# A change to a kernel

A Trainium2 kernel in Tile for eight cores. Each change is traced through the code before it is run; then its result is given, and at the end why.

## The inputs

From the reference program:

~~~python
D_MODEL = 1024
BATCH = 1
SEQ = 512
DEPTH = 1
N_MOD = 6
GLA_HEADS = 4
GLA_DK = D_MODEL // 2
GLA_DV = D_MODEL
GLA_HEAD_K = GLA_DK // GLA_HEADS
GLA_HEAD_V = GLA_DV // GLA_HEADS
GLA_LOWRANK = 16
GLA_TAU = 16.0
GLA_CHUNK = 64
DIL_PATTERNS = ((128, 1), (512, 4), (2048, 16))
DIL_GROUPS = len(DIL_PATTERNS)
DIL_HEADS_PER_GROUP = 8
DIL_HEAD_DIM = 64
DIL_HEADS = DIL_GROUPS * DIL_HEADS_PER_GROUP
DIL_WIDTH = DIL_HEADS * DIL_HEAD_DIM
DIL_OUT = DIL_HEADS_PER_GROUP * DIL_HEAD_DIM
DIL_BLOCK = 128
REL_BUCKETS = 32
REL_MAX_DIST = 2048
IN_SPLITS = (GLA_DK, GLA_DK, GLA_DV, GLA_DV, GLA_LOWRANK, DIL_WIDTH, DIL_WIDTH, DIL_WIDTH, D_MODEL, D_MODEL)
IN_COLS = sum(IN_SPLITS)
MOE_GROUPS = 4
MOE_EXPERTS = 8
MOE_TOPK = 2
MOE_FF = D_MODEL // 2
LN_EPS = 1e-5
kernel_name = "hybrid_gla_dilated_attn_hmoe_deepnorm"
~~~

The reference program's inputs, by name, type and shape, before any split over the cores:

~~~text
x: bfloat16 [1, 512, 1024]
c: bfloat16 [1, 1024]
rel_bias: bfloat16 [32, 24]
w_ada: bfloat16 [1, 1024, 6144]
b_ada: bfloat16 [1, 6144]
w_in: bfloat16 [1, 1024, 9744]
w_gla_gate: bfloat16 [1, 16, 512]
b_gla_gate: bfloat16 [1, 512]
gla_norm: bfloat16 [1, 1024]
w_proj_gla: bfloat16 [1, 1024, 1024]
w_proj_attn: bfloat16 [1, 512, 1024]
w_out: bfloat16 [1, 1024, 1024]
ln1_g: bfloat16 [1, 1024]
ln1_b: bfloat16 [1, 1024]
w_router_group: bfloat16 [1, 1024, 4]
b_router_group: bfloat16 [1, 4]
w_router_expert: bfloat16 [1, 1024, 32]
b_router_expert: bfloat16 [1, 32]
w_exp_gate: bfloat16 [1, 4, 8, 1024, 512]
w_exp_up: bfloat16 [1, 4, 8, 1024, 512]
w_exp_down: bfloat16 [1, 4, 8, 512, 1024]
ln2_g: bfloat16 [1, 1024]
ln2_b: bfloat16 [1, 1024]
~~~

## The kernel

This version passes the check below. Parts that the changes do not touch are left out, as marked.

~~~python
import math
import ml_dtypes
import numpy as np
import concourse.bass as bass
from concourse import mybir
from concourse.kernels.custom_comms import mesh
ALL = ("core_a", "core_b", "hbm")
GROUP = [list(range(8))]
BF, F16, F32, F32R = mybir.dt.bfloat16, mybir.dt.float16, mybir.dt.float32, mybir.dt.float32r
ACT = mybir.ActivationFunctionType
ALU = mybir.AluOpType
NEG = -1.0e30
ALPHA = 2.0 ** 0.25
EPS = 1e-5
# ... lines 15 to 29 left out
def _bias_onehot():
    oh = np.zeros((33, 1536), np.float32)
# ... lines 32 to 39 left out
def _consts():
# ... lines 41 to 44 left out
    causal = (i[:, None] <= i[None, :]).astype(np.float32)
    pair = 0.5 * ((i[:, None] % 64) == (i[None, :] % 64))
    iota = np.broadcast_to(i[None, :], (128, 128))
    return np.concatenate([ident, anti, tri, causal, pair, iota], 1).astype(ml_dtypes.bfloat16)
def kernel(tc, ins, outs):
    nc = tc.nc
    v, s, g, pe, sp = nc.vector, nc.scalar, nc.gpsimd, nc.tensor, nc.sync
    cst_d = nc.inline_tensor(_consts(), name="cst_d")
    oh_d = nc.inline_tensor(_bias_onehot(), name="oh_d")
    vec_d = nc.dram_tensor("vec_d", [1536], BF)
    pid = sp.partition_id()
    par = v.partition_id() % 2
    def after(dma, inst):
        tc.add_manual_dep(dma.ins, inst.ins.name, mybir.DependencyInfo(mybir.DependencyClass.Sync, mybir.DependencyReason.DATA), reason="pace the load")
    W = tc.sbuf_pool(name="wts", bufs=1)
    with W as wp:
        cst = wp.tile([128, 768], BF, name="cst")
        c1 = wp.tile([128, 1], BF, name="c1")
        b48 = wp.tile([48, 128], BF, name="b48")
        ng8 = wp.tile([8, 128], BF, name="ng8")
        early = tc.sbuf_pool(name="early", bufs=1)
        ep = early.__enter__()
        x_sb = ep.tile([128, 4, 1024], BF, name="x_sb", tag="A8")
        xT = ep.tile([128, 8, 512], BF, name="xT", tag="B8")
        uT = ep.tile([128, 8, 512], F16, name="uT")
        wtpool = tc.sbuf_pool(name="wtp", bufs=1, side="right")
        wt_ = wtpool.__enter__()
        WT = {n: wt_.tile([128, 8, m], BF, name=n) for n, m in (("w_q2l", 128), ("w_q", 128), ("w_k", 128), ("w_v", 256), ("w_q01", 128), ("w_k01", 128), ("w_k2", 64), ("w_vd", 192), ("w_r", 128), ("w_ga", 128), ("w_gd", 128))}
        wada2 = wt_.tile([128, 4096], BF, name="wada2")
        yg = ep.tile([128, 512], F16, name="yg")
        ya = ep.tile([64, 512], F16, name="ya")
        lrx = ep.tile([32, 512], F16, name="lrx")
        wgt = ep.tile([32, 128], BF, name="wgt")
        Hk = ep.tile([128, 520], BF, name="Hk")
        Hk12 = ep.tile([128, 2, 128], BF, name="Hk12")
        pool0 = tc.sbuf_pool(name="e0", bufs=1)
        e0 = pool0.__enter__()
        wada = e0.tile([128, 2048], BF, name="wada")
        sp.dma_start(out=c1[:], in_=ins["c"].rearrange("o (p f) -> p (o f)", f=1))
        for i in range(2):
            sp.dma_start(out=wada[:, 1024 * i:1024 * i + 1024], in_=ins["w_ada"][0][:, 1024 * i:1024 * i + 1024])
        sp.dma_start(out=cst[:], in_=cst_d[:, :])
        sp.dma_start(out=b48[:], in_=ins["b_ada"][0, :].rearrange("(a b) -> a b", b=128))
        xv = ins["x"][0].rearrange("(t p) d -> p t d", p=128)
        for i in range(4):
            sp.dma_start(out=x_sb[:, i:i + 1], in_=xv[:, i:i + 1])
        win = ins["w_in"][0]
        h128 = (pid // 2) * 128
        def load_cols(dst, off, n):
            return sp.dma_start(out=dst, in_=win[:, bass.ds(off, n)].rearrange("(k p) c -> p k c", p=128))
        Z_Q, Z_K, Z_V, Z_R, Z_LR, Z_QD, Z_KD, Z_VD, Z_GA, Z_GD = 0, 512, 1024, 2048, 3072, 3088, 4624, 6160, 7696, 8720
        w_q2l = WT["w_q2l"]
        g.memset(w_q2l[:, :, 16:64], 0.0)
        load_cols(w_q2l[:, :, 64:128], Z_QD + 1024 + pid * 64, 64)
        sp.dma_start(out=w_q2l[:, :, 0:16], in_=win[:, Z_LR:Z_LR + 16].rearrange("(k p) c -> p k c", p=128))
        sp.dma_start(out=wgt[0:16, :], in_=ins["w_gla_gate"][0][:, bass.ds(h128, 128)])
        sp.dma_start(out=wgt[16:17, :], in_=ins["b_gla_gate"][:, bass.ds(h128, 128)])
# ... lines 102 to 109 stand in the diff
        xo = wp.tile([128, 512], BF, name="xo")
        lnp = {nm: wp.tile([128, 512], BF, name=nm) for nm in ("ln1_g", "ln1_b", "ln2_g", "ln2_b")}
        wrb = wp.tile([128, 8, 36], BF, name="wrb")
        brb = wp.tile([1, 36], BF, name="brb")
# ... lines 114 to 160 stand in the diff
        id32 = wp.tile([128, 128], F32, name="id32")
        v.tensor_copy(id32[:], ident)
        tri16 = wp.tile([128, 128], F16, name="tri16")
        g.tensor_copy(tri16[:], cst[:, 256:384])
        pair32 = wp.tile([128, 128], F32, name="pair32")
        g.tensor_copy(pair32[:], cst[:, 512:640])
        causal = cst[:, 384:512]
        iota = cst[:, 640:768]
        al_hi = float(np.float16(ALPHA))
        aHi = wp.tile([128, 128], F16, name="aHi")
        g.tensor_scalar_mul(aHi[:], ident, al_hi)
        aLo = wp.tile([128, 128], F16, name="aLo")
        g.tensor_scalar_mul(aLo[:], ident, ALPHA - al_hi)
        id32r = wp.tile([128, 128], F32R, name="id32r")
        g.tensor_copy(id32r[:], ident)
        ones16 = wp.tile([128, 128], F16, name="ones16")
        g.memset(ones16[:], 1.0)
        mhalf = wp.tile([128, 4], F32, name="mhalf")
        g.memset(mhalf[:], -0.5)
        mods = wp.tile([128, 48], F32, name="mods")
        md = mods[:]
        with tc.psum_pool(name="ps0", bufs=1) as ps0:
            th1 = wp.tile([128, 1], F32, name="th1")
            s.activation(th1[:], c1[:], ACT.Tanh, scale=0.5)
            v.tensor_scalar(th1[:], th1[:], 0.5, 0.5, op0=ALU.mult, op1=ALU.add)
            cT = wp.tile([128, 1], F16, name="cT")
            v.tensor_tensor(cT[:], th1[:], c1[:], op=ALU.mult)
            mps = ps0.tile([128, 16], F32, name="mps")
# ... lines 189 to 195 stand in the diff
            pe.transpose(bps[:], b48[:], ident[0:48, 0:48])
            bT = wp.tile([128, 48], F32, name="bT")
            v.tensor_copy(bT[:], bps[:])
            v.tensor_scalar_add(bT[:, 8:16], bT[:, 8:16], 1.0)
            v.tensor_scalar_add(bT[:, 32:40], bT[:, 32:40], 1.0)
            for kk in range(4):
                xp = ps0.tile([128, 2, 4, 128], BF, name="xp", bufs=2)
                for k2 in range(2):
                    for t in range(4):
                        pe.transpose(xp[:, k2, t], x_sb[:, t, (kk * 2 + k2) * 128:(kk * 2 + k2 + 1) * 128], ident)
# ... lines 206 to 231 stand in the diff
            def zT(wt, m):
                p = mm()
                for k in range(8):
                    pe.matmul(p[0:m, :], lhsT=wt[:, k, 0:m], rhs=uT[:, k], start=k == 0, stop=k == 7)
                return p
            g.memset(lrx[:], 1.0)
            q2T = ep.tile([128, 512], F16, name="q2T")
            p = zT(w_q2l, 128)
            v.tensor_copy(lrx[0:16, :], p[0:16, :])
            s.mul(q2T[64:128, :], p[64:128, :], 0.125)
            ph = mm()
            pe.matmul(ph[:], lhsT=wgt[0:17, :], rhs=lrx[0:17, :], start=True, stop=True)
            ab = ep.tile([128, 512], F32, name="ab")
            s.activation(ab[:], ph[:], ACT.Abs)
            s.activation(ab[:], ab[:], ACT.Exp, scale=-1.0)
            s.activation(ab[:], ab[:], ACT.Ln, bias=1.0)
            lg = ep.tile([128, 512], F32, name="lg")
            v.scalar_tensor_tensor(lg[:], in0=ph[:], scalar=0.0, in1=ab[:], op0=ALU.min, op1=ALU.subtract)
# ... lines 250 to 253 left out
            v.tensor_tensor_scan(Bt[:, 1:513], ones5[:].broadcast_to([128, 512]), lg[:], 0.0, ALU.mult, ALU.add)
# ... lines 255 to 258 left out
            dC = ep.tile([128, 4, 2, 64], F32, name="dC")
            d0 = ep.tile([128, 4, 128], F32, name="d0")
            dL = ep.tile([128, 4, 128], F32, name="dL")
            v.tensor_tensor(dAB[:].rearrange("p c h t -> p (c h) t"), Bt[:, 1:513].rearrange("p (c t) -> p c t", c=8),
                            Bt[:, 1:513].rearrange("p (c t) -> p c t", c=8)[:, :, 31:32].broadcast_to([128, 8, 64]), op=ALU.subtract)
            g.tensor_tensor(dC[:].rearrange("p c h t -> p c (h t)"), B3, B3[:, :, 63:64].broadcast_to([128, 4, 128]), op=ALU.subtract)
            v.tensor_tensor(d0[:], B3, B0[:, :, 0:1].broadcast_to([128, 4, 128]), op=ALU.subtract)
            g.tensor_tensor(dL[:], B3, B3[:, :, 127:128].broadcast_to([128, 4, 128]), op=ALU.subtract)
            dec = ep.tile([128, 4], F32, name="dec")
            s.activation(dec[:], d0[:, :, 127], ACT.Exp, scale=1.0 / 16)
# ... lines 269 to 274 left out
            s.activation(eQC[:], dC[:, :, 1], ACT.Exp, scale=1.0 / 16)
            s.activation(eKC[:], dC[:, :, 0], ACT.Exp, scale=-1.0 / 16)
# ... lines 277 to 280 left out
            p = zT(w_q, 128)
            s.mul(qf[:].rearrange("p c h t -> p (c h t)"), p[:], 128.0 ** -0.5)
            p = zT(w_k, 128)
            v.tensor_copy(kf[:].rearrange("p c h t -> p (c h t)"), p[:])
            vf = ep.tile([128, 4, 256], F32R, name="vf")
            for t in range(4):
                p = mm()
                for k in range(8):
                    pe.matmul(p[:, 0:256], lhsT=uT[:, k, t * 128:(t + 1) * 128], rhs=w_v[:, k], start=k == 0, stop=k == 7)
                (s.copy if t % 2 else v.tensor_copy)(vf[:, t], p[:, 0:256])
# ... lines 291 to 301 stand in the diff
            Kl = ep.tile([128, 4, 128], F32, name="Kl", tag="lg")
            v.tensor_tensor(Qd[:], qf[:], eQ[:], op=ALU.mult)
            v.tensor_tensor(KA[:, :, 0], kf[:, :, 0], eK[:, :, 0], op=ALU.mult)
            g.tensor_tensor(KB[:, :, 1], kf[:, :, 1], eK[:, :, 1], op=ALU.mult)
            v.tensor_tensor(QC[:], qf[:, :, 1], eQC[:], op=ALU.mult)
# ... lines 307 to 346 stand in the diff
            p = zT(w_q01, 128)
            s.mul(q01[:], p[:], 0.125)
            p = zT(w_k01, 128)
            v.tensor_copy(k01[:], p[:])
            p = mm()
            for k in range(8):
                pe.matmul(p[64:128, :], lhsT=w_k2[:, k], rhs=uT[:, k], start=k == 0, stop=k == 7)
            s.copy(k2T[64:128, :], p[64:128, :])
            vd = ep.tile([128, 4, 192], F16, name="vd")
            uR = uT[:].rearrange("p k (l r) -> p k r l", r=4)
            for r in range(4):
                p = mm()
                for k in range(8):
                    pe.matmul(p[:, 0:192], lhsT=uR[:, k, r], rhs=w_vd[:, k], start=k == 0, stop=k == 7)
                (s.copy if r % 2 else v.tensor_copy)(vd[:, r], p[:, 0:192])
# ... lines 362 to 382 stand in the diff
                pe.matmul(sc[:, 512:640], lhsT=anti, rhs=Hk12[:, 0], start=True, stop=False)
                pe.matmul(sc[:, 512:640], lhsT=qR01[64:128, r], rhs=kR01[64:128, r], start=False, stop=True)
                pe.matmul(sc[:, 640:768], lhsT=anti, rhs=Hk12[:, 1], start=True, stop=False)
                pe.matmul(sc[:, 640:768], lhsT=qR2[64:128, r], rhs=kR2[64:128, r], start=False, stop=True)
                nm = ep.tile([128, 1], F32, name="nm", bufs=2)
                v.tensor_reduce(nm[:], sc[:], axis=mybir.AxisListType.X, op=ALU.max, negate=True)
                P = ep.tile([128, 768], F16, name="P", bufs=2)
                den = ep.tile([128, 1], F32, name="den", bufs=2)
                s.activation(P[:], sc[:], ACT.Exp, bias=nm[:], accum_out=den[:])
                v.reciprocal(den[:], den[:])
                v.tensor_scalar_mul(P[:], P[:], den[:])
                pt = ps.tile([128, 768], F16, name="pt")
                for b in range(6):
                    pe.transpose(pt[:, b * 128:(b + 1) * 128], P[:, b * 128:(b + 1) * 128], id16[:])
                PT = ep.tile([128, 768], F16, name="PT", bufs=2)
                (s.copy if r % 2 else v.tensor_copy)(PT[:], pt[:])
                p = mm()
                for b in range(6):
# ... lines 401 to 406 stand in the diff
            sgd = wp.tile([128, 512], F32, name="sgd")
            for wt, dst in ((w_ga, sga), (w_gd, sgd)):
# ... lines 409 to 424 stand in the diff
            v.tensor_copy(ngT[:], ngps[:, 0:8])
# ... lines 426 to 441 stand in the diff
                v.tensor_tensor(wog[:, a * 512:a * 512 + 512], mod_row(2, a)[:], wo[:, a * 512:a * 512 + 512], op=ALU.mult)
            G2 = wp.tile([128, 512], F32, name="G2")
            B2 = wp.tile([128, 512], F32, name="B2")
            g2b = wp.tile([128, 512], F32, name="g2b")
            p = mod_row(4, None)
            v.tensor_tensor(G2[:], p[:], lnp["ln1_g"][:], op=ALU.mult)
            v.tensor_tensor(B2[:], p[:], lnp["ln1_b"][:], op=ALU.mult)
            p = mod_row(3, None)
            v.tensor_tensor(B2[:], p[:], B2[:], op=ALU.add)
            s.copy(g2b[:], mod_row(5, None)[:])
            wr = wp.tile([128, 8, 36], F32, name="wr")
            g.tensor_copy(wr[:], wrb[:])
            br = wp.tile([1, 36], F32, name="br")
            g.tensor_copy(br[:], brb[:])
            one1 = wp.tile([1, 64], F32, name="one1")
# ... lines 457 to 484 stand in the diff
            def mm():
                return ps.tile([128, 512], F32, name="mm")
            def scatter(src, dst, h, rows=None):
                with tc.collective(replica_groups=GROUP, shared_outs=[dst[:, h]], sems=1) as cc:
                    (recv,) = cc.sems
                    inc = 0
                    for a in range(2):
                        inc += cc.remote_dma_broadcast_einops(dst[a * 64:a * 64 + 64, h], src[:, h, :, a], remote_sem=recv,
                                                              rearrange="R (S p) t f -> S (t p) R f")
                    cc.wait_inc(recv, inc, acquire=[dst[:, h]])
            yp = lp.tile([128, 2, 4, 2, 256], F16, name="yp")
            Z = lp.tile([128, 2, 8, 256], F16, name="Z")
            pr = mm()
            for lhs in (aHi, aLo):
                pe.matmul(pr[:], lhsT=lhs[:], rhs=xo[:], start=lhs is aHi, stop=False, skip_group_check=True)
            wogv = wog[:].rearrange("p (a h f) -> p h a f", a=2, h=2)
            for h in range(2):
                for t in range(4):
                    p = mm()
# ... lines 504 to 515 stand in the diff
                    v.bn_stats(st[:, h], res[:, h * 256:h * 256 + 256])
                mv = lp.tile([128, 2], F32, name="mv", bufs=2)
                v.bn_aggr(mv[:], st[:].rearrange("p h s -> p (h s)"))
                v.scalar_tensor_tensor(mv[:, 1:2], in0=mv[:, 0:1], scalar=mv[:, 0:1], in1=mv[:, 1:2], op0=ALU.mult, op1=ALU.add)
                p = mm()
                pe.matmul(p[:, 0:2], lhsT=pair32[:], rhs=mv[:], start=True, stop=True)
                me = lp.tile([128, 2], F32, name="me", bufs=2)
                v.tensor_copy(me[:], p[:, 0:2])
                vr = lp.tile([128, 1], F32, name="vr", bufs=2)
                v.scalar_tensor_tensor(vr[:], in0=me[:, 0:1], scalar=me[:, 0:1], in1=me[:, 1:2], op0=ALU.mult, op1=ALU.subtract)
                v.tensor_scalar(vr[:], vr[:], -1.0, EPS, op0=ALU.mult, op1=ALU.add)
                rr = lp.tile([128, 1], F32, name="rr", bufs=2)
                g.tensor_tensor(rr[:], vr[:], mhalf[:, 0:1], op=ALU.pow)
                return me, rr
            me1, rr1 = stats(pr)
            zf = lp.tile([128, 512], F32, name="zf")
            v.scalar_tensor_tensor(zf[:], in0=pr[:], scalar=me1[:, 0:1], in1=G2[:], op0=ALU.subtract, op1=ALU.mult)
            u2 = lp.tile([128, 512], F32, name="u2")
            v.scalar_tensor_tensor(u2[:], in0=zf[:], scalar=rr1[:], in1=B2[:], op0=ALU.mult, op1=ALU.add)
            u2h = lp.tile([128, 512], F16, name="u2h")
            s.copy(u2h[:], u2[:])
            U = lp.tile([128, 4, 1024], F16, name="U")
            with tc.collective(replica_groups=GROUP, shared_outs=[U[:]], sems=1) as cc:
                (recv,) = cc.sems
                inc = 0
                for a in range(2):
                    inc += cc.remote_dma_broadcast_einops(U[:, :, a * 512:a * 512 + 512], u2h[a * 64:a * 64 + 64, :], remote_sem=recv,
                                                          repeat="R (t p) f -> S (R p) t f", sizes={"t": 4, "p": 16})
                cc.wait_inc(recv, inc, acquire=[U[:]])
            xz = lp.tile([128, 512], F32, name="xz", tag="zf")
            v.scalar_tensor_tensor(xz[:], in0=pr[:], scalar=me1[:, 0:1], in1=lnp["ln1_g"][:], op0=ALU.subtract, op1=ALU.mult)
            x1 = lp.tile([128, 512], F32, name="x1")
            v.scalar_tensor_tensor(x1[:], in0=xz[:], scalar=rr1[:], in1=lnp["ln1_b"][:], op0=ALU.mult, op1=ALU.add)
            p = mm()
            for j in range(4):
                pe.transpose(p[:, j * 128:(j + 1) * 128], u2[:, j * 128:(j + 1) * 128], id32[:])
            u2T = lp.tile([128, 4, 2, 64], F32, name="u2T")
            v.tensor_copy(u2T[:].rearrange("p j a t -> p (j a t)"), p[:])
            pl = mm()
# ... lines 555 to 560 left out
            v.tensor_reduce(ngm[:], L[:, 0:4], axis=mybir.AxisListType.X, op=ALU.max, negate=True)
            eg = lp.tile([64, 4], F32, name="eg")
            se = lp.tile([64, 1], F32, name="se")
            s.activation(eg[:], L[:, 0:4], ACT.Exp, bias=ngm[:], accum_out=se[:])
            pen = lp.tile([64, 4], F32, name="pen")
            v.tensor_scalar(pen[:], L[:, 0:4], ngm[:], 0.0, op0=ALU.add, op1=ALU.is_lt)
            lem = lp.tile([64, 4, 8], F32, name="lem")
            v.scalar_tensor_tensor(lem[:], in0=pen[:].rearrange("p (g o) -> p g o", o=1).broadcast_to([64, 4, 8]), scalar=NEG,
                                   in1=L[:, 4:36].rearrange("p (g e) -> p g e", g=4), op0=ALU.mult, op1=ALU.add)
# ... lines 570 to 577 left out
            v.scalar_tensor_tensor(cw[:], in0=lem[:].rearrange("p g e -> p (g e)"), scalar=m8[:, 1:2], in1=ex[:], op0=ALU.is_ge, op1=ALU.mult, accum_out=sw[:])
            v.tensor_tensor(sw[:], sw[:], se[:], op=ALU.mult)
# ... lines 580 to 583 left out
            mesh.tile_mesh_alltoall_device(tc, M[:], cwT[:], "R (t p) S g -> S (R p) t g", sizes={"t": 4, "p": 16}, replica_groups=GROUP)
            A = lp.tile([128, 4, 4], F16, name="A")
            v.tensor_scalar(A[:], M[:], 0.0, None, op0=ALU.is_gt)
            Mh = lp.tile([128, 4, 4], F16, name="Mh")
            v.tensor_copy(Mh[:], M[:])
            pp = mm()
            pe.matmul(pp[:, 0:16], lhsT=tri16[:], rhs=A[:].rearrange("p t g -> p (t g)"), start=True, stop=False, skip_group_check=True)
            for t in range(3):
                pe.matmul(pp[:, 4 * t + 4:16], lhsT=ones16[:], rhs=A[:, t:t + 1].broadcast_to([128, 3 - t, 4]), start=False, stop=t == 2, skip_group_check=True)
            pos = lp.tile([128, 16], F32, name="pos")
            v.scalar_tensor_tensor(pos[:], in0=pp[:, 0:16], scalar=1.0, in1=A[:].rearrange("p t g -> p (t g)"), op0=ALU.add, op1=ALU.mult)
            v.tensor_scalar_add(pos[:], pos[:], -1.0)
            pc = mm()
# ... lines 597 to 599 left out
            v.tensor_reduce(cm[:], pc[:, 0:4], axis=mybir.AxisListType.X, op=ALU.max)
            cmi = lp.tile([128, 1], mybir.dt.int32, name="cmi")
            v.tensor_copy(cmi[:], cm[:])
            def moe_round(base):
                P = lp.tile([128, 4, 4, 128], F16, name="Pd")
                pr = lp.tile([128, 16], F32, name="pr")
                if base:
                    v.tensor_scalar_add(pr[:], pos[:], -float(base))
                else:
                    pr = pos
                for t in range(4):
# ... lines 611 to 625 stand in the diff
                    for t in range(4):
                        pe.matmul(pw[:, 0:1], lhsT=P[:, t, e], rhs=Mh[:, t, e:e + 1], start=t == 0, stop=t == 3)
                    ws = lp.tile([128, 1], F32, name=f"ws{e}")
                    v.tensor_copy(ws[:], pw[:, 0:1])
                    pq = ps.tile([128, 512], F16, name="mm")
                    for t in range(4):
                        pe.transpose(pq[:, t * 128:(t + 1) * 128], P[:, t, e], id16[:])
                    PTe = lp.tile([128, 512], F16, name=f"PT{e}")
                    v.tensor_copy(PTe[:], pq[:])
                    PT.append(PTe)
                    ga_, up_ = mm(), mm()
                    for dst, wt in ((ga_, weg[e]), (up_, weu[e])):
                        for f in range(4):
                            for k in range(8):
                                pe.matmul(dst[:, f * 128:(f + 1) * 128], lhsT=wt[:, k, f * 128:(f + 1) * 128],
                                          rhs=X[:, k, e * 128:(e + 1) * 128], start=k == 0, stop=k == 7)
                    sl = lp.tile([128, 512], F32, name="sl", bufs=2)
                    s.activation(sl[:], ga_[:], ACT.Silu)
                    hT = lp.tile([128, 512], F16, name="hT", bufs=2)
                    v.tensor_tensor(hT[:], sl[:], up_[:], op=ALU.mult)
                    Ye = lp.tile([128, 1024], F16, name=f"Y{e}")
                    for a in range(2):
                        p = mm()
                        for f in range(4):
                            pe.matmul(p[:], lhsT=hT[:, f * 128:(f + 1) * 128], rhs=wed[e][:, f, a * 512:a * 512 + 512], start=f == 0, stop=f == 3)
# ... lines 651 to 654 left out
                    Y.append(Ye)
                return PT, Y
            yp2 = lp.tile([128, 2, 4, 2, 256], F16, name="yp2", tag="yp")
            def combine(PT, Y, add):
                for h in range(2):
                    for t in range(4):
                        p = mm()
# ... lines 662 to 664 left out
                        dst = yp2[:, h, t].rearrange("p a f -> p (a f)")
                        if add:
                            v.tensor_tensor(dst, p[:], dst, op=ALU.add)
                        else:
                            (s.copy if t % 2 else v.tensor_copy)(dst, p[:])
# ... lines 670 to 677 left out
            Z2 = lp.tile([128, 2, 8, 256], F16, name="Z2", tag="Z")
# ... lines 679 to 693 left out
            for h in range(2):
# ... lines 695 to 697 left out
                with tc.collective(replica_groups=GROUP, shared_outs=[O[h]], sems=1) as cc:
# ... lines 699 to 709 left out
~~~

## The check

Each version is built for the chip and then run in the instruction-level simulator with its race detector on. The run must end, and the outputs must be finite and agree with the reference within bounds. A version can fail by a data race, a semaphore race, a deadlock, NaN or inf, wrong values, a read of memory that it has not written, or a refusal by the build. The simulator fills memory that was never written with NaN and refuses most reads of bytes that still belong to an earlier tile. Tile gives a tile its slot at its first write; tiles of one tag take their slots in the order in which the code first writes them, while other ready work may be reordered; a deadlock over slots is found when the kernel is built.

## Change 1, to the kernel above

~~~diff
--- before.py
+++ after.py
@@ -102,8 +102,8 @@
         w_q, w_k, w_v = WT["w_q"], WT["w_k"], WT["w_v"]
         w_q01, w_k01, w_k2, w_vd = WT["w_q01"], WT["w_k01"], WT["w_k2"], WT["w_vd"]
         w_r, w_ga, w_gd = WT["w_r"], WT["w_ga"], WT["w_gd"]
-        tab = e0.tile([33, 3], BF, name="tab")
-        oh = e0.tile([33, 1536], BF, name="oh")
+        tab = ep.tile([33, 3], BF, name="tab")
+        oh = ep.tile([33, 1536], BF, name="oh")
         wpg = wp.tile([128, 8, 128], BF, name="wpg")
         wpa = wp.tile([64, 8, 128], BF, name="wpa")
         wo = wp.tile([128, 1024], BF, name="wo")
@@ -114,47 +114,56 @@
         weg = [wp.tile([128, 8, 512], BF, name=f"weg{e}") for e in range(3)]
         weu = [wp.tile([128, 8, 512], BF, name=f"weu{e}") for e in range(3)]
         wed = []
-        def load_gu(e, gate):
+        chain = []
+        def paced(dst, src):
+            d = sp.dma_start(out=dst, in_=src)
+            if len(chain) >= 2:
+                after(d, chain[-2])
+            chain.append(d)
+        def load_gu(e):
             for dst, nm in ((weg[e], "w_exp_gate"), (weu[e], "w_exp_up")):
                 for hf in range(2):
-                    d = sp.dma_start(out=dst[:, 4 * hf:4 * hf + 4], in_=ins[nm][0, e, 0][512 * hf:512 * hf + 512].rearrange("(k p) f -> p k f", p=128))
-                    if gate is not None:
-                        after(d, gate)
+                    paced(dst[:, 4 * hf:4 * hf + 4], ins[nm][0, e, 0][512 * hf:512 * hf + 512].rearrange("(k p) f -> p k f", p=128))
         def loads_after_mods(gate):
-            after(load_cols(w_q[:], Z_Q + h128, 128), gate)
-            load_cols(w_k[:], Z_K + h128, 128)
-            load_cols(w_v[:], Z_V + (pid // 2) * 256, 256)
-            sp.dma_start(out=tab[0:32, :], in_=ins["rel_bias"].rearrange("b (g h) -> b g h", g=3)[:, :, bass.ds(pid, 1)].rearrange("b g o -> b (g o)"))
-            sp.dma_start(out=oh[:], in_=oh_d[:, :])
-            load_cols(w_q01[:, :, 0:64], Z_QD + pid * 64, 64)
-            load_cols(w_q01[:, :, 64:128], Z_QD + 512 + pid * 64, 64)
-            load_cols(w_k01[:, :, 0:64], Z_KD + pid * 64, 64)
-            load_cols(w_k01[:, :, 64:128], Z_KD + 512 + pid * 64, 64)
-            load_cols(w_k2[:], Z_KD + 1024 + pid * 64, 64)
+            def ld(dst, src):
+                after(sp.dma_start(out=dst, in_=src), gate)
+            def cols(dst, off, n):
+                ld(dst, win[:, bass.ds(off, n)].rearrange("(k p) c -> p k c", p=128))
+            cols(w_q[:], Z_Q + h128, 128)
+            cols(w_k[:], Z_K + h128, 128)
+            cols(w_v[:], Z_V + (pid // 2) * 256, 256)
+            ld(tab[0:32, :], ins["rel_bias"].rearrange("b (g h) -> b g h", g=3)[:, :, bass.ds(pid, 1)].rearrange("b g o -> b (g o)"))
+            ld(oh[:], oh_d[:, :])
+            cols(w_q01[:, :, 0:64], Z_QD + pid * 64, 64)
+            cols(w_q01[:, :, 64:128], Z_QD + 512 + pid * 64, 64)
+            cols(w_k01[:, :, 0:64], Z_KD + pid * 64, 64)
+            cols(w_k01[:, :, 64:128], Z_KD + 512 + pid * 64, 64)
+            cols(w_k2[:], Z_KD + 1024 + pid * 64, 64)
             for j in range(3):
-                load_cols(w_vd[:, :, 64 * j:64 * j + 64], Z_VD + 512 * j + pid * 64, 64)
-            load_cols(w_r[:], Z_R + pid * 128, 128)
+                cols(w_vd[:, :, 64 * j:64 * j + 64], Z_VD + 512 * j + pid * 64, 64)
+            cols(w_r[:], Z_R + pid * 128, 128)
             for i in range(2):
-                sp.dma_start(out=wada2[:, 2048 * i:2048 * i + 2048], in_=ins["w_ada"][0][:, 2048 + 2048 * i:4096 + 2048 * i])
-            load_cols(w_ga[:], Z_GA + pid * 128, 128)
-            load_cols(w_gd[:], Z_GD + pid * 128, 128)
-            sp.dma_start(out=ng8[:], in_=ins["gla_norm"][0, :].rearrange("(a b) -> a b", b=128))
-            sp.dma_start(out=wpg[:], in_=ins["w_proj_gla"][0].rearrange("(k p) c -> p k c", p=128))
-            sp.dma_start(out=wpa[:], in_=ins["w_proj_attn"][0].rearrange("(k p) c -> p k c", p=64))
-            sp.dma_start(out=wo[:], in_=ins["w_out"][0])
+                ld(wada2[:, 2048 * i:2048 * i + 2048], ins["w_ada"][0][:, 2048 + 2048 * i:4096 + 2048 * i])
+            cols(w_ga[:], Z_GA + pid * 128, 128)
+            cols(w_gd[:], Z_GD + pid * 128, 128)
+            ld(ng8[:], ins["gla_norm"][0, :].rearrange("(a b) -> a b", b=128))
+            ld(wpg[:], ins["w_proj_gla"][0].rearrange("(k p) c -> p k c", p=128))
+            ld(wpa[:], ins["w_proj_attn"][0].rearrange("(k p) c -> p k c", p=64))
+            ld(wo[:], ins["w_out"][0])
             for nm in ("ln1_g", "ln1_b", "ln2_g", "ln2_b"):
                 for a in range(2):
-                    sp.dma_start(out=lnp[nm][a * 64:a * 64 + 64, :], in_=ins[nm][0:1, a * 512:a * 512 + 512].broadcast_to([64, 512]))
+                    ld(lnp[nm][a * 64:a * 64 + 64, :], ins[nm][0:1, a * 512:a * 512 + 512].broadcast_to([64, 512]))
             xov = ins["x"][0].rearrange("(t r p) (a f) -> r a t p f", t=4, r=8, p=16, a=2)
             for a in range(2):
                 for t in range(4):
-                    sp.dma_start(out=xo[a * 64 + t * 16:a * 64 + t * 16 + 16, :], in_=xov[bass.ds(pid, 1), a, t].rearrange("o p f -> (o p) f"))
-            sp.dma_start(out=wrb[:, :, 0:4], in_=ins["w_router_group"][0].rearrange("(k p) c -> p k c", p=128))
-            sp.dma_start(out=wrb[:, :, 4:36], in_=ins["w_router_expert"][0].rearrange("(k p) c -> p k c", p=128))
-            sp.dma_start(out=brb[:, 0:4], in_=ins["b_router_group"][:, :])
-            sp.dma_start(out=brb[:, 4:36], in_=ins["b_router_expert"][:, :])
-            load_gu(0, None)
-            load_gu(1, None)
+                    ld(xo[a * 64 + t * 16:a * 64 + t * 16 + 16, :], xov[bass.ds(pid, 1), a, t].rearrange("o p f -> (o p) f"))
+            ld(wrb[:, :, 0:4], ins["w_router_group"][0].rearrange("(k p) c -> p k c", p=128))
+            ld(wrb[:, :, 4:36], ins["w_router_expert"][0].rearrange("(k p) c -> p k c", p=128))
+            ld(brb[:, 0:4], ins["b_router_group"][:, :])
+            ld(brb[:, 4:36], ins["b_router_expert"][:, :])
+            load_gu(0)
+            load_gu(1)
+            load_gu(2)
         ident, anti = cst[:, 0:128], cst[:, 128:256]
         id16 = wp.tile([128, 128], F16, name="id16")
         v.tensor_copy(id16[:], ident)
@@ -189,7 +198,8 @@
             for j in range(16):
                 pe.matmul(mps[:, j:j + 1], lhsT=wada[:, j * 128:(j + 1) * 128], rhs=cT[:], start=True, stop=True)
             mo = wp.tile([128, 16], F32, name="mo")
-            v.tensor_copy(mo[:], mps[:])
+            gate1 = v.tensor_copy(mo[:], mps[:])
+            loads_after_mods(gate1)
             MG = wp.tile([128, 8, 16], F32, name="MG")
             mesh.tile_mesh_allgather_device(tc, MG[:], mo[:], "R p f -> S p R f", replica_groups=GROUP)
             bps = ps0.tile([128, 48], BF, name="bps")
@@ -206,26 +216,13 @@
                 eng = v.tensor_copy if kk % 2 == 0 else s.copy
                 eng(xT[:, 2 * kk:2 * kk + 2], xp[:].rearrange("p a t q -> p a (t q)"))
         v.tensor_reduce(md[:, 0:16], MG[:].rearrange("p r j -> p j r"), axis=mybir.AxisListType.X, op=ALU.add)
-        gate1 = v.tensor_tensor(md[:, 0:16], md[:, 0:16], bT[:, 0:16], op=ALU.add)
+        v.tensor_tensor(md[:, 0:16], md[:, 0:16], bT[:, 0:16], op=ALU.add)
         for k in range(8):
             v.tensor_scalar(uT[:, k], xT[:, k], md[:, 8 + k:9 + k], md[:, k:k + 1], op0=ALU.mult, op1=ALU.add)
-        loads_after_mods(gate1)
         v.memset(tab[32:33, :], NEG)
         with tc.psum_pool(name="ps1", bufs=1) as ps:
             def mm(name="mm"):
-                return ps.tile([128, 512], F32, name="mm", bufs=3)
-            vrow = e0.tile([1, 1536], BF, name="vrow")
-            for i in range(3):
-                p = mm()
-                if i < 2:
-                    pe.matmul(p[0:1, :], lhsT=tab[:, 0:1], rhs=oh[:, 512 * i:512 * i + 512], start=True, stop=True)
-                else:
-                    pe.matmul(p[0:1, 0:256], lhsT=tab[:, 1:2], rhs=oh[:, 1024:1280], start=True, stop=True)
-                    pe.matmul(p[0:1, 256:512], lhsT=tab[:, 2:3], rhs=oh[:, 1280:1536], start=True, stop=True)
-                s.copy(vrow[:, 512 * i:512 * i + 512], p[0:1, :])
-            s.dma_start(out=vec_d[:].rearrange("(o n) -> o n", o=1), in_=vrow[:])
-            s.dma_start(out=Hk[:, 0:515], in_=bass.AP(tensor=vec_d, offset=0, ap=[[4, 128], [1, 515]]))
-            s.dma_start(out=Hk12[:], in_=bass.AP(tensor=vec_d, offset=1024, ap=[[1, 128], [256, 2], [1, 128]]))
+                return ps.tile([128, 512], F32, name="mm", bufs=6)
             pool0.__exit__(None, None, None)
             pool1 = tc.sbuf_pool(name="e1", bufs=1, reuse_waits="tile")
             ep1, ep = ep, pool1.__enter__()
@@ -291,11 +288,11 @@
             KA = ep.tile([128, 4, 2, 64], F32R, name="KA")
             KB = ep.tile([128, 4, 2, 64], F32R, name="KB")
             KC = ep.tile([128, 4, 2, 64], F32R, name="KC")
-            zer = ep.tile([128, 4, 64], F32, name="zer")
+            zer = ep.tile([128, 1, 1], F32, name="zer")
             g.memset(zer[:], 0.0)
-            g.tensor_copy(KA[:, :, 1], zer[:])
-            g.tensor_copy(KB[:, :, 0], zer[:])
-            g.tensor_copy(KC[:, :, 1], zer[:])
+            g.tensor_copy(KA[:, :, 1], zer[:].broadcast_to([128, 4, 64]))
+            g.tensor_copy(KB[:, :, 0], zer[:].broadcast_to([128, 4, 64]))
+            g.tensor_copy(KC[:, :, 1], zer[:].broadcast_to([128, 4, 64]))
             Qd = ep.tile([128, 4, 2, 64], F32R, name="Qd")
             QC = ep.tile([128, 4, 64], F32R, name="QC")
             Qi = ep.tile([128, 4, 128], F32R, name="Qi")
@@ -307,40 +304,18 @@
             g.tensor_tensor(KC[:, :, 0], kf[:, :, 0], eKC[:], op=ALU.mult)
             v.tensor_tensor(Kl[:], kf[:].rearrange("p c h t -> p c (h t)"), dL[:], op=ALU.mult)
             g.tensor_tensor(Qi[:], qf[:].rearrange("p c h t -> p c (h t)"), d0[:], op=ALU.mult)
-            pt = mm()
-            KlT = ep.tile([128, 3, 128], F32R, name="KlT")
-            for c in range(3):
-                pe.transpose(pt[:, c * 128:(c + 1) * 128], Kl[:, c], id32[:])
-            v.tensor_copy(KlT[:], pt[:, 0:384].rearrange("p (c k) -> p c k", c=3))
-            S = []
-            for c in range(3):
-                p = mm()
-                pe.matmul(p[:, 0:256], lhsT=KlT[:, c], rhs=vf[:, c], start=True, stop=True)
-                sn = ep.tile([128, 256], F32R, name=f"S{c}")
-                if c == 0:
-                    v.tensor_copy(sn[:], p[:, 0:256])
+            vrow = ep.tile([1, 1536], BF, name="vrow")
+            for i in range(3):
+                p = mm()
+                if i < 2:
+                    pe.matmul(p[0:1, :], lhsT=tab[:, 0:1], rhs=oh[:, 512 * i:512 * i + 512], start=True, stop=True)
                 else:
-                    v.scalar_tensor_tensor(sn[:], in0=S[-1][:].bitcast(F32), scalar=dec[:, c:c + 1], in1=p[:, 0:256], op0=ALU.mult, op1=ALU.add)
-                S.append(sn)
-            po = ps.tile([128, 4, 256], F32, name="po")
-            on = ep.tile([128, 4, 128], F16, name="on")
-            ss = ep.tile([128, 4], F32, name="ss")
-            sq = ep.tile([128, 256], F32, name="sq", bufs=2)
-            rs = ep.tile([128, 4], F32, name="rs")
-            for c in range(4):
-                p = mm()
-                pe.matmul(p[:, 0:64], lhsT=KA[:, c].rearrange("p h t -> p (h t)"), rhs=Qd[:, c, 0], start=True, stop=True)
-                pe.matmul(p[:, 64:128], lhsT=KB[:, c].rearrange("p h t -> p (h t)"), rhs=Qd[:, c, 1], start=True, stop=False)
-                pe.matmul(p[:, 64:128], lhsT=KC[:, c].rearrange("p h t -> p (h t)"), rhs=QC[:, c], start=False, stop=True)
-                at = ep.tile([128, 128], F32R, name="at", bufs=2)
-                v.tensor_tensor(at[:], p[:, 0:128], causal, op=ALU.mult)
-                pe.matmul(po[:, c], lhsT=at[:], rhs=vf[:, c], start=True, stop=c == 0)
-                if c:
-                    pe.matmul(po[:, c], lhsT=Qi[:, c], rhs=S[c - 1][:], start=False, stop=True)
-                s.activation(sq[:], po[:, c], ACT.Square, accum_out=ss[:, c:c + 1])
-                v.tensor_scalar(ss[:, c:c + 1], ss[:, c:c + 1], 1.0 / 256, EPS, op0=ALU.mult, op1=ALU.add)
-                g.tensor_tensor(rs[:, c:c + 1], ss[:, c:c + 1], mhalf[:, 0:1], op=ALU.pow)
-                v.tensor_scalar_mul(on[:, c], po[:, c, bass.ds(par * 128, 128)], rs[:, c:c + 1])
+                    pe.matmul(p[0:1, 0:256], lhsT=tab[:, 1:2], rhs=oh[:, 1024:1280], start=True, stop=True)
+                    pe.matmul(p[0:1, 256:512], lhsT=tab[:, 2:3], rhs=oh[:, 1280:1536], start=True, stop=True)
+                s.copy(vrow[:, 512 * i:512 * i + 512], p[0:1, :])
+            s.dma_start(out=vec_d[:].rearrange("(o n) -> o n", o=1), in_=vrow[:])
+            s.dma_start(out=Hk[:, 0:515], in_=bass.AP(tensor=vec_d, offset=0, ap=[[4, 128], [1, 515]]))
+            s.dma_start(out=Hk12[:], in_=bass.AP(tensor=vec_d, offset=1024, ap=[[1, 128], [256, 2], [1, 128]]))
             q01 = ep.tile([128, 512], F16, name="q01")
             k01 = ep.tile([128, 512], F16, name="k01")
             k2T = ep.tile([128, 512], F16, name="k2T")
@@ -362,21 +337,71 @@
             p = zT(w_r, 128)
             tr = ep.tile([128, 512], F32, name="tr", tag="ab")
             s.activation(tr[:], p[:], ACT.Tanh, scale=0.5)
-            g.tensor_scalar(tr[:], tr[:], 0.5, 0.5, op0=ALU.mult, op1=ALU.add)
+            v.tensor_scalar(tr[:], tr[:], 0.5, 0.5, op0=ALU.mult, op1=ALU.add)
             sr = ep.tile([128, 512], F32, name="sr", tag="lg")
             v.tensor_tensor(sr[:], p[:], tr[:], op=ALU.mult)
-            pt = ps.tile([128, 768], F16, name="pt")
-            for c in range(4):
-                pe.transpose(pt[:, c * 128:(c + 1) * 128], on[:, c], id16[:])
-            v.tensor_tensor(yg[:], pt[:, 0:512], sr[:], op=ALU.mult)
-            Yg = ep1.tile([128, 8, 512], F16, name="Yg", tag="A8")
-            mesh.tile_mesh_allgather_device(tc, Yg[:], yg[:], "R p f -> S p R f", replica_groups=GROUP)
+            p = mm()
+            for j in range(32):
+                pe.matmul(p[:, j:j + 1], lhsT=wada2[:, j * 128:(j + 1) * 128], rhs=cT[:], start=True, stop=True)
+            mo2 = wp.tile([128, 32], F32, name="mo2")
+            v.tensor_copy(mo2[:], p[:, 0:32])
+            MG2 = wp.tile([128, 8, 32], F32, name="MG2")
+            mesh.tile_mesh_allgather_device(tc, MG2[:], mo2[:], "R p f -> S p R f", replica_groups=GROUP)
+            v.tensor_reduce(md[:, 16:48], MG2[:].rearrange("p r j -> p j r"), axis=mybir.AxisListType.X, op=ALU.add)
+            v.tensor_tensor(md[:, 16:48], md[:, 16:48], bT[:, 16:48], op=ALU.add)
+        with tc.psum_pool(name="psa", bufs=1, reuse_waits="tile") as ps:
+            def mm():
+                return ps.tile([128, 512], F32, name="mm", bufs=3)
+            pt = mm()
+            KlT = ep.tile([128, 4, 128], F32R, name="KlT", tag="ab")
+            for c in range(3):
+                pe.transpose(pt[:, c * 128:(c + 1) * 128], Kl[:, c], id32[:])
+            v.tensor_copy(KlT[:, 0:3], pt[:, 0:384].rearrange("p (c k) -> p c k", c=3))
+            S = []
+            for c in range(3):
+                p = mm()
+                pe.matmul(p[:, 0:256], lhsT=KlT[:, c], rhs=vf[:, c], start=True, stop=True)
+                sn = ep.tile([128, 256], F32R, name=f"S{c}")
+                if c == 0:
+                    v.tensor_copy(sn[:], p[:, 0:256])
+                else:
+                    v.scalar_tensor_tensor(sn[:], in0=S[-1][:].bitcast(F32), scalar=dec[:, c:c + 1], in1=p[:, 0:256], op0=ALU.mult, op1=ALU.add)
+                S.append(sn)
+            oraw = ep.tile([128, 4, 128], F32, name="oraw")
+            on = ep.tile([128, 4, 128], F16, name="on")
+            ss = ep.tile([128, 4], F32, name="ss")
+            rs = ep.tile([128, 4], F32, name="rs")
+            def gla_chunk(c):
+                p = mm()
+                pe.matmul(p[:, 0:64], lhsT=KA[:, c].rearrange("p h t -> p (h t)"), rhs=Qd[:, c, 0], start=True, stop=True)
+                pe.matmul(p[:, 64:128], lhsT=KB[:, c].rearrange("p h t -> p (h t)"), rhs=Qd[:, c, 1], start=True, stop=False)
+                pe.matmul(p[:, 64:128], lhsT=KC[:, c].rearrange("p h t -> p (h t)"), rhs=QC[:, c], start=False, stop=True)
+                at = ep.tile([128, 128], F32R, name="at", bufs=2)
+                v.tensor_tensor(at[:], p[:, 0:128], causal, op=ALU.mult)
+                po = mm()
+                if c:
+                    pe.matmul(po[:, 0:256], lhsT=Qi[:, c], rhs=S[c - 1][:], start=True, stop=False)
+                pe.matmul(po[:, 0:256], lhsT=at[:], rhs=vf[:, c], start=c == 0, stop=True)
+                sq = ep.tile([128, 256], F16, name="sq")
+                s.activation(sq[:], po[:, 0:256], ACT.Square, accum_out=ss[:, c:c + 1])
+                v.tensor_copy(oraw[:, c], po[:, bass.ds(par * 128, 128)])
+            def gla_out():
+                v.tensor_scalar(ss[:], ss[:], 1.0 / 256, EPS, op0=ALU.mult, op1=ALU.add)
+                g.tensor_tensor(rs[:], ss[:], mhalf[:], op=ALU.pow)
+                v.tensor_tensor(on[:], oraw[:], rs[:].rearrange("p (c o) -> p c o", o=1).broadcast_to([128, 4, 128]), op=ALU.mult)
+                pt = ps.tile([128, 768], F16, name="pt")
+                for c in range(4):
+                    pe.transpose(pt[:, c * 128:(c + 1) * 128], on[:, c], id16[:])
+                v.tensor_tensor(yg[:], pt[:, 0:512], sr[:], op=ALU.mult)
+                Yg = ep1.tile([128, 8, 512], F16, name="Yg", tag="A8")
+                mesh.tile_mesh_allgather_device(tc, Yg[:], yg[:], "R p f -> S p R f", replica_groups=GROUP)
+                return Yg
             kR01 = k01[:].rearrange("p (l r) -> p r l", r=4)
             kR2 = k2T[:].rearrange("p (l r) -> p r l", r=4)
             qR01 = q01[:].rearrange("p (l r) -> p r l", r=4)
             qR2 = q2T[:].rearrange("p (l r) -> p r l", r=4)
-            for r in range(4):
-                sc = ps.tile([128, 768], F32, name="sc")
+            def dil(r):
+                sc = ps.tile([128, 768], F32, name="sc", bufs=2)
                 hk = Hk[:, 3 - r:3 - r + 512].rearrange("p (l r) -> p r l", r=4)
                 pe.matmul(sc[:, 0:512], lhsT=anti, rhs=hk, start=True, stop=False)
                 pe.matmul(sc[:, 0:512], lhsT=qR01[0:64, r], rhs=kR01[0:64], start=False, stop=True)
@@ -401,6 +426,11 @@
                     vb = vd[:, b, 0:64] if b < 4 else vd[:, r, 64 * (b - 3):64 * (b - 3) + 64]
                     pe.matmul(p[0:64, 0:128], lhsT=vb, rhs=PT[:, b * 128:(b + 1) * 128], start=b == 0, stop=b == 5)
                 s.copy(ya[:].rearrange("p (l r) -> p r l", r=4)[:, r], p[0:64, 0:128])
+            for i in range(4):
+                gla_chunk(i)
+                if i == 3:
+                    Yg = gla_out()
+                dil(i)
             Ya = ep1.tile([64, 8, 512], F16, name="Ya", tag="B8")
             mesh.tile_mesh_allgather_device(tc, Ya[:], ya[:], "R p f -> S p R f", replica_groups=GROUP)
             sga = wp.tile([128, 512], F32, name="sga")
@@ -409,16 +439,7 @@
                 p = zT(wt, 128)
                 s.activation(dst[:], p[:], ACT.Tanh, scale=0.5)
                 g.tensor_scalar(dst[:], dst[:], 0.5, 0.5, op0=ALU.mult, op1=ALU.add)
-            p = mm()
-            for j in range(32):
-                pe.matmul(p[:, j:j + 1], lhsT=wada2[:, j * 128:(j + 1) * 128], rhs=cT[:], start=True, stop=True)
-            mo2 = wp.tile([128, 32], F32, name="mo2")
-            v.tensor_copy(mo2[:], p[:, 0:32])
-            MG2 = wp.tile([128, 8, 32], F32, name="MG2")
-            mesh.tile_mesh_allgather_device(tc, MG2[:], mo2[:], "R p f -> S p R f", replica_groups=GROUP)
             wtpool.__exit__(None, None, None)
-            v.tensor_reduce(md[:, 16:48], MG2[:].rearrange("p r j -> p j r"), axis=mybir.AxisListType.X, op=ALU.add)
-            v.tensor_tensor(md[:, 16:48], md[:, 16:48], bT[:, 16:48], op=ALU.add)
             ngps = mm()
             pe.matmul(ngps[:, 0:8], lhsT=ng8[:], rhs=ident[0:8, 0:8], start=True, stop=True)
             ngT = wp.tile([128, 8], F32, name="ngT")
@@ -426,16 +447,19 @@
             wpn = wp.tile([128, 8, 128], F16, name="wpn")
             for k in range(8):
                 g.tensor_scalar_mul(wpn[:, k], wpg[:, k], ngT[:, k:k + 1])
+            mdr = wp.tile([128, 48], F32R, name="mdr")
+            v.tensor_copy(mdr[:], md)
             def mod_row(idx, a):
                 p = mm()
+                if a is None:
+                    lhs = ep.tile([128, 4, 2, 64], F32R, name="mlhs", tag="dC")
+                    g.tensor_copy(lhs[:], md[:, idx * 8:idx * 8 + 8].rearrange("p (a j o) -> p j a o", a=2, o=1).broadcast_to([128, 4, 2, 64]))
                 for j in range(4):
-                    lhs = wp.tile([128, 2, 64], F32R, name="mlhs", bufs=2)
                     if a is None:
-                        src = md[:, idx * 8:idx * 8 + 8].rearrange("p (a j) -> p a j", a=2)[:, :, j:j + 1].broadcast_to([128, 2, 64])
+                        src = lhs[:, j].rearrange("p a t -> p (a t)")
                     else:
-                        src = md[:, idx * 8 + a * 4 + j:idx * 8 + a * 4 + j + 1].rearrange("p (a o) -> p a o", a=1).broadcast_to([128, 2, 64])
-                    g.tensor_copy(lhs[:], src)
-                    pe.matmul(p[:, j * 128:(j + 1) * 128], lhsT=lhs[:].rearrange("p a t -> p (a t)"), rhs=id32r[:], start=True, stop=True)
+                        src = mdr[:, idx * 8 + a * 4 + j:idx * 8 + a * 4 + j + 1].broadcast_to([128, 128])
+                    pe.matmul(p[:, j * 128:(j + 1) * 128], lhsT=src, rhs=id32r[:], start=True, stop=True)
                 return p
             wog = wp.tile([128, 1024], F16, name="wog")
             for a in range(2):
@@ -457,28 +481,31 @@
             g.memset(one1[:], 1.0)
             pool1.__exit__(None, None, None)
             pg = mm()
-            gate2 = pe.matmul(pg[:], lhsT=wpn[:, 0], rhs=Yg[:, 0], start=True, stop=False)
+            pe.matmul(pg[:], lhsT=wpn[:, 0], rhs=Yg[:, 0], start=True, stop=False)
             for k in range(1, 8):
                 pe.matmul(pg[:], lhsT=wpn[:, k], rhs=Yg[:, k], start=False, stop=k == 7)
             v.tensor_tensor(sga[:], pg[:], sga[:], op=ALU.mult)
             pa = mm()
-            gate3 = pe.matmul(pa[:], lhsT=wpa[:, 0], rhs=Ya[:, 0], start=True, stop=False)
+            pe.matmul(pa[:], lhsT=wpa[:, 0], rhs=Ya[:, 0], start=True, stop=False)
             for k in range(1, 8):
                 pe.matmul(pa[:], lhsT=wpa[:, k], rhs=Ya[:, k], start=False, stop=k == 7)
             v.tensor_tensor(sgd[:], pa[:], sgd[:], op=ALU.mult)
             mT = wp.tile([128, 512], F16, name="mT")
             v.tensor_tensor(mT[:], sga[:], sgd[:], op=ALU.add)
         early.__exit__(None, None, None)
-        load_gu(2, gate2)
         wedpool = tc.sbuf_pool(name="wedp", bufs=1, side="right")
         dp = wedpool.__enter__()
         weg.append(dp.tile([128, 8, 512], BF, name="weg3"))
         weu.append(dp.tile([128, 8, 512], BF, name="weu3"))
         wed = [dp.tile([128, 4, 1024], BF, name=f"wed{e}") for e in range(4)]
-        load_gu(3, gate3)
-        def load_d(e, gate):
+        def load_d(e):
             for hf in range(2):
-                after(sp.dma_start(out=wed[e][:, 2 * hf:2 * hf + 2], in_=ins["w_exp_down"][0, e, 0][256 * hf:256 * hf + 256].rearrange("(k p) f -> p k f", p=128)), gate)
+                paced(wed[e][:, 2 * hf:2 * hf + 2], ins["w_exp_down"][0, e, 0][256 * hf:256 * hf + 256].rearrange("(k p) f -> p k f", p=128))
+        load_d(0)
+        load_d(1)
+        load_gu(3)
+        load_d(2)
+        load_d(3)
         late = tc.sbuf_pool(name="late", bufs=1)
         lp = late.__enter__()
         with tc.psum_pool(name="ps2", bufs=8) as ps:
@@ -504,12 +531,9 @@
                     pe.matmul(p[:], lhsT=mT[:, t * 128:(t + 1) * 128], rhs=wogv[:, h], start=True, stop=True)
                     (s.copy if t % 2 else v.tensor_copy)(yp[:, h, t].rearrange("p a f -> p (a f)"), p[:])
                 scatter(yp, Z, h)
-            gate4 = None
             for h in range(2):
                 for R in range(8):
-                    gate4 = pe.matmul(pr[:, h * 256:h * 256 + 256], lhsT=id16[:], rhs=Z[:, h, R], start=False, stop=R == 7, skip_group_check=True)
-            load_d(0, gate4)
-            load_d(1, gate4)
+                    pe.matmul(pr[:, h * 256:h * 256 + 256], lhsT=id16[:], rhs=Z[:, h, R], start=False, stop=R == 7, skip_group_check=True)
             def stats(res):
                 st = lp.tile([128, 2, 6], F32, name="st", bufs=2)
                 for h in range(2):
@@ -611,15 +635,11 @@
                     for e in range(4):
                         v.tensor_scalar(P[:, t, e], iota, pr[:, 4 * t + e:4 * t + e + 1], None, op0=ALU.is_equal)
                 X = lp.tile([128, 8, 512], F16, name="X")
-                gate5 = None
                 for k in range(8):
                     p = mm()
                     for t in range(4):
-                        gate5 = pe.matmul(p[:], lhsT=U[:, t, k * 128:(k + 1) * 128], rhs=P[:, t].rearrange("p e q -> p (e q)"), start=t == 0, stop=t == 3)
+                        pe.matmul(p[:], lhsT=U[:, t, k * 128:(k + 1) * 128], rhs=P[:, t].rearrange("p e q -> p (e q)"), start=t == 0, stop=t == 3)
                     (s.copy if k % 2 else v.tensor_copy)(X[:, k], p[:])
-                if not base:
-                    load_d(2, gate5)
-                    load_d(3, gate5)
                 PT, Y = [], []
                 for e in range(4):
                     pw = mm()
~~~

### Trace

1. Hunks in order.
 - `tab`, `oh` move from pool `e0` to `early`.
 - Loads: `paced` chains the expert loads two apart. Every load in `loads_after_mods` waits on a gate. `load_gu(2)` joins them.
 - `gate1` becomes the copy into `mo`, and the loads are issued there.
 - `ps1`: `mm` goes from 3 to 6 buffers. The `vrow`/`Hk` block leaves this place.
 - `zer` shrinks to `[128, 1, 1]` and is broadcast.
 - The state and chunk block (`KlT`, `S`, `po`) leaves; the `vrow` block takes its place, with `vrow` in `e1`.
 - `sr` stays. The `mo2`/`MG2` gather moves up. A new PSUM pool `psa` (`mm` 3, `sc` 2, `pt` 1) holds the transposes of `Kl`, the chunks and the dilated blocks.
 - The old `mo2` block goes. `mod_row` uses `mdr` and one `mlhs` with tag `dC`.
 - Expert loads lose `gate2` to `gate5`; `load_d` and `load_gu(3)` are issued early.

2. `tab` and `oh`: do they outlive their reads? They are read by the `vrow` matmuls, after `pool0.__exit__`. They now belong to `early`, closed after `mT`. `ld(tab[0:32, :], ...)` and `ld(oh[:], oh_d[:, :])` come earlier in the code, and `v.memset(tab[32:33, :], NEG)` fills row 32. Every row is written first.

3. Loads: does `paced` wait on itself? The first two expert DMAs find `len(chain) < 2`. The third waits for the first, and the last of `load_gu(2)`, the twelfth, waits for the tenth. Edges only point back. `load_gu(3)` is called after `weg.append` and `weu.append`, and `load_d` after `wed` is rebuilt, so indices 0 to 3 exist. The right-side space of `WT` is released by `wtpool.__exit__` ahead of `wedpool`. The gate itself needs only `wada`, `cT` and `mps`, none of them loaded behind the gate.

4. `zer` broadcast over `[128, 4, 64]` is a SBUF read by GpSimd with step 0, and partition 0 still steps one row. The memset precedes the three copies. This closes.

5. PSUM of `psa`: `mm` takes 3 banks. `sc` is 768 × 4 = 3072 bytes, two banks, and two of them make 4. `pt` is 1536 bytes, one bank. That is 8 banks, all of PSUM. `ps1` holds 6 banks, so `psa` overlaps every one of them. Slices `0:512`, `512:640` and `640:768` each stay in one bank.

6. Tags in `e1`, taken as first-write order. Tag `ab`: `ab`, `tr`, `KlT`. Tag `lg`: `lg`, `Kl`, `sr`. Tag `dC`: `dC`, then three `mlhs`. All have one buffer. For `dC`, the old reads (`eQC`, `eKC`) are long past, and each `mlhs` waits only for the four matmuls before it. That closes.

7. Tag `lg`: who reads `Kl` now, and when? It is written by `v.tensor_tensor(Kl[:], kf[:]..., dL[:], ...)`. Its reads are `pe.transpose(pt[:, c * 128:(c + 1) * 128], Kl[:, c], id32[:])`. Before the change these stood ahead of `sr`; now they stand after it, inside `psa`. So `v.tensor_tensor(sr[:], p[:], tr[:], op=ALU.mult)` must wait for three transposes written later in the code. That alone is no cycle, because other ready work may go ahead. The question is whether the transposes wait on `sr`.

8. What the transposes need: `Kl`, `id32` and a slot for `pt = mm()` in `psa`. That slot lies over `ps1` banks, so it needs an earlier `ps1` tile released. The `p` of `zT(w_r, 128)` is a `ps1` tile whose last reader is the `sr` multiply. If that `p` covers the bank given to `pt`, then `sr` waits for `Kl`, `Kl` for the transposes, the transposes for the bank, and the bank for `sr`: a cycle.

9. Which bank? The printed `mm()` calls of `ps1` in order: `w_q2l` 0, `ph` 1, `w_q` 2, `w_k` 3, `vf` 4 to 7, `vrow` 8 to 10, `w_q01` 11, `w_k01` 12, `k2T` 13, `vd` 14 to 17, `w_r` 18, `mo2` 19. With 6 buffers in rotation, 18 mod 6 = 0: `w_r` sits in slot 0, `mo2` in slot 1. The first `mm()` of `psa` is `pt`, its slot 0. `ps0` is closed before `ps1` opens, and `ps1` before `psa`, so both pools start from the same base, and under rotation both are bank 0.

10. Does `reuse_waits="tile"` cut this? It would limit the wait to tiles that share the bank. In rotation that is the very tile held by `sr`. If the free list gave `pt` bank 1 or 2 instead, the transposes would run, `Kl` would be released, `sr` would be written, `tr` freed, and `KlT` take tag `ab`. The printed lines do not settle how a free slot is picked, so the cycle is likely rather than certain. A wait for the whole of `ps1` would make it certain.

11. A second look at `ab`: `KlT` needs `tr` released, and `tr` is read by `sr`. `KlT` is written by `v.tensor_copy(KlT[:, 0:3], ...)`, after `sr` in the code as well. `KlT` therefore hangs on the same knot but does not add a separate cycle: `Kl` is freed by the transposes, not by `KlT`.

12. Chunk code: `po` starts with `Qi` under `start=True` for c ≥ 1, and `at` follows with `start=c == 0`. For c = 0 only `at` runs, with start. In `p`, the start at `64:128` clears the bits of the bank, but `0:64` is already finished; the Trainium skill on PSUM says data stays when bits are cleared. `oraw` is filled for all four chunks before `gla_out` at i = 3. The `pow` in `gla_out` reads `mhalf[:]`, `[128, 4]`, all memset.

13. Names: `zT` calls `mm` from the enclosing scope, so after the rebind it draws from `psa`; `w_ga` and `w_gd` get live slots. `mdr` is copied from all 48 columns of `md`, after both reductions. A stationary operand with step 0 keeps its partitions in dim 0. `mlhs` is `p j a t`, and `lhs[:, j]` gives 128 columns, half per `a`, as before.

14. Space: `early` gains about 3.1 KB. `e1` gains `vrow` 3072 and `oraw` 2048, and loses about 1020 (`zer`), 1536 (`KlT`) and 1536 (`sq`). `wp` loses 1024 and gains 192. Net growth is a little over 3 KB; tiles on left-out lines stop the total from being formed.

15. Weighing. Loads, values, names and banks close. The one open fault is the read of `Kl` moved behind `sr` of the same one-buffer tag, with the transposes' bank held by the `p` that `sr` must read. Under rotation this is a closed loop that the build would report. The forecast is a deadlock, with doubt left by the choice of slot.

Verdict before the run: it deadlocks (chance of passing: 40 in 100).

### Result

The version deadlocked.

~~~text
concourse.bass_interp.DeadlockException: Deadlock detected!
Tile sr_568 (needed by I-569, InstTensorTensor from kernel.py::342) is waiting for a slot of tag 'lg' of pool 'e1' (bufs=1); all of that tag's slots are held by Kl_460.
Tile mlhs_900 (needed by I-901, InstTensorCopy from kernel.py::456) is waiting for a slot of tag 'dC' of pool 'e1' (bufs=1); all of that tag's slots are held by mlhs_891.
If the tiles on a line above must be live at the same time, raise bufs= for their tag or give some of them another tag.
Core 0, ins I-614, BassTilePoolBoundary (release boundary of pool ps1) from kernel.py::223 deadlocked waiting for instruction I-569, InstTensorTensor from kernel.py::342 to complete in instruction I-614
Core 0, ins I-614, BassTilePoolBoundary (release boundary of pool ps1) from kernel.py::223 deadlocked waiting for instruction I-3345, BassTileRelease from test.py::544 to start in instruction I-614
Core 0, ins I-615, BassTilePoolBoundary (alloc boundary of pool psa) from kernel.py::352 deadlocked waiting for instruction I-614, BassTilePoolBoundary (release boundary of pool ps1) from kernel.py::223 to start in instruction I-615
Core 0, ins I-620, InstMatmult from kernel.py::358 deadlocked waiting for instruction I-615, BassTilePoolBoundary (alloc boundary of pool psa) from kernel.py::352 to complete in instruction I-620
Core 0, ins I-621, InstMatmult from kernel.py::358 deadlocked waiting for instruction I-615, BassTilePoolBoundary (alloc boundary of pool psa) from kernel.py::352 to complete in instruction I-621
Core 0, ins I-621, InstMatmult from kernel.py::358 deadlocked waiting for instruction I-620, InstMatmult from kernel.py::358 to start in instruction I-621
Core 0, ins I-622, InstMatmult from kernel.py::358 deadlocked waiting for instruction I-620, InstMatmult from kernel.py::358 to start in instruction I-622
Core 0, ins I-622, InstMatmult from kernel.py::358 deadlocked waiting for instruction I-621, InstMatmult from /
~~~

## Trying a fix

Step 7 finds it, and the last sentence of step 10 makes it certain: I-569 (`sr_568`) waits for `Kl_460` in `lg`; boundary I-614 waits for I-569, I-615 for I-614, transposes I-620 and I-621 for I-615. `mlhs_900` looks downstream. The message is cut. `sr` must leave `lg`.

~~~diff
--- before.py
+++ after.py
@@ -339,6 +339,5 @@
             s.activation(tr[:], p[:], ACT.Tanh, scale=0.5)
             v.tensor_scalar(tr[:], tr[:], 0.5, 0.5, op0=ALU.mult, op1=ALU.add)
-            sr = ep.tile([128, 512], F32, name="sr", tag="lg")
-            v.tensor_tensor(sr[:], p[:], tr[:], op=ALU.mult)
+            v.tensor_tensor(tr[:], p[:], tr[:], op=ALU.mult)
             p = mm()
             for j in range(32):
@@ -354,5 +353,5 @@
                 return ps.tile([128, 512], F32, name="mm", bufs=3)
             pt = mm()
-            KlT = ep.tile([128, 4, 128], F32R, name="KlT", tag="ab")
+            KlT = ep.tile([128, 4, 128], F32R, name="KlT", tag="lg")
             for c in range(3):
                 pe.transpose(pt[:, c * 128:(c + 1) * 128], Kl[:, c], id32[:])
@@ -393,5 +392,5 @@
                 for c in range(4):
                     pe.transpose(pt[:, c * 128:(c + 1) * 128], on[:, c], id16[:])
-                v.tensor_tensor(yg[:], pt[:, 0:512], sr[:], op=ALU.mult)
+                v.tensor_tensor(yg[:], pt[:, 0:512], tr[:], op=ALU.mult)
                 Yg = ep1.tile([128, 8, 512], F16, name="Yg", tag="A8")
                 mesh.tile_mesh_allgather_device(tc, Yg[:], yg[:], "R p f -> S p R f", replica_groups=GROUP)
~~~

The product stays in `tr`, so no write in `ps1` waits for `Kl`. `KlT` must leave `ab`, since `tr` now lives until `yg`; in `lg` it waits only for the three transposes that it already follows. All these tiles are 2048 bytes, so no space is added. The message names no other blocked tag except `dC`, whose matmuls stood behind the boundary. A race hidden by the deadlock remains possible. Chance of passing: 80 in 100.

The patched version passed the check.

The run confirms that taking `sr` out of `lg` ends the deadlock and that `KlT` in `lg` and the space fit; the patched version was not run on a chip. The patch cures the fault for the check and leaves the early gather and `psa` in place. It gives up `KlT` in `ab` and holds that slot until the write of `yg`. Leaving `lg` is not the only cure: another place to mend, not run here, is the order. The transposes of `Kl` would draw from `ps1` and stand ahead of the `sr` multiply, with `KlT` in a tag whose slot waits for nothing in `psa`.

## Why change 1 failed

The deciding rule is a one-slot tag plus a pool boundary that takes the earlier pool as a whole; the first is in the code and the message, the second is in the message. In the kernel before the change `Kl` and `sr` already shared `lg`, but the transposes came before `sr` and drew from the same PSUM pool as its `p`, so `Kl` was free in time.

On a chip. The build stops while the instructions are being ordered, so no program exists and nothing reaches a chip.

The trace in hindsight. Steps 7 and 8 found the loop, but its PSUM link did not need the shared bank that step 8 made its condition. Step 10's "It would limit the wait to tiles that share the bank" is false here: `psa` carries `reuse_waits="tile"`, and its alloc boundary still waits for the release boundary of `ps1`. Step 10, "the transposes would run" with another bank, is false for the same reason. So the rotation in step 9 ("both are bank 0") was a guess that did not decide the case; its count of 20 `mm()` calls, with `w_r` at 18, recounts right. Step 10 itself named the whole-pool wait as making the cycle certain, and the result settles that doubt. Step 11 holds: `Kl` is freed by the transposes, not by `KlT`. The patched version passed with `dC` untouched, so the `mlhs` line was no second fault. Step 1's "Every load in `loads_after_mods` waits on a gate" is false for the expert loads: `load_gu` goes through `paced`, which adds no edge to the gate, and its first two DMAs get no edge at all. This played no part in the deadlock.

To carry over. When a change moves the last reads of a one-slot tile into a later PSUM pool that takes over an earlier pool's banks, check whether the instruction that first writes the next tile of that tag, or one that waits for it, still uses the earlier pool. If so, and the later pool's boundary waits for the whole earlier pool, that closes a cycle whichever bank is given. With more than one slot the same holds when all slots of the tag are held in this way.
